# A change to a kernel

A Trainium2 kernel in raw Bass. Each change is traced through the code before it is run; then its result is given, and at the end why.

## The inputs

From the reference program:

~~~python
D_MODEL = 1024
BATCH = 1
SEQ = 256
DEPTH = 2
N_MIXERS = 4
ROPE_THETA = 500000.0
NORM_EPS = 1e-6
QBLK = 128
NEG_INF = -1e30
POS_BIG = 1e30
D_FF = ((-(-8 * D_MODEL // 3) + 255) // 256) * 256
NSA_HEAD_DIM = 64
NSA_HEADS = D_MODEL // NSA_HEAD_DIM
NSA_KV_HEADS = 4
CMP_LEN = 32
CMP_STRIDE = 16
CMP_HIDDEN = 4 * NSA_HEAD_DIM
SEL_LEN = 64
SEL_TOP = 16
NSA_WIN = 512
MLA_HEADS = 16
MLA_NOPE = 64
MLA_ROPE = 32
MLA_V = 64
MLA_Q_LORA = 768
MLA_KV_LORA = 256
SWA_HEADS = 16
SWA_KV_HEADS = 2
SWA_HEAD_DIM = 64
SWA_WIN = 128
DIFF_HEAD_DIM = 64
DIFF_HEADS = D_MODEL // (2 * DIFF_HEAD_DIM)
kernel_name = "hybrid_nsa_mla_swa_diff_interleaved"
~~~

The reference program's inputs, by name, type and shape:

~~~text
x: float32 [1, 256, 1024]
positions: int32 [1, 256]
ln_mix_pre: float32 [2, 1024]
ln_mix_post: float32 [2, 1024]
ln_ffn_pre: float32 [2, 1024]
ln_ffn_post: float32 [2, 1024]
ffn_w_gate: float32 [2, 1024, 2816]
ffn_w_up: float32 [2, 1024, 2816]
ffn_w_down: float32 [2, 2816, 1024]
nsa_w_in: float32 [1, 1024, 2608]
nsa_cmp_pe_k: float32 [1, 32, 64]
nsa_cmp_w1_k: float32 [1, 2048, 256]
nsa_cmp_w2_k: float32 [1, 256, 64]
nsa_cmp_pe_v: float32 [1, 32, 64]
nsa_cmp_w1_v: float32 [1, 2048, 256]
nsa_cmp_w2_v: float32 [1, 256, 64]
nsa_w_out: float32 [1, 1024, 1024]
mla_w_in: float32 [1, 1024, 1056]
mla_q_norm: float32 [1, 768]
mla_kv_norm: float32 [1, 256]
mla_w_q_up: float32 [1, 768, 1536]
mla_w_kv_up: float32 [1, 256, 2048]
mla_w_out: float32 [1, 1024, 1024]
swa_w_in: float32 [0, 1024, 1280]
swa_sinks: float32 [0, 16]
swa_w_out: float32 [0, 1024, 1024]
diff_w_in: float32 [0, 1024, 3072]
diff_lam_q1: float32 [0, 64]
diff_lam_k1: float32 [0, 64]
diff_lam_q2: float32 [0, 64]
diff_lam_k2: float32 [0, 64]
diff_subln: float32 [0, 128]
diff_w_out: float32 [0, 1024, 1024]
~~~

## The kernel

This version passes the check below. Parts that the changes do not touch are left out, as marked.

~~~python
import math
from contextlib import ExitStack
import concourse.bass as bass
from concourse import mybir
from concourse.alu_op_type import AluOpType as ALU
F32 = mybir.dt.float32
F32R = mybir.dt.float32r
I32 = mybir.dt.int32
ACT = mybir.ActivationFunctionType
AX = mybir.AxisListType
P = 128
SEQ, D, F = 256, 1024, 2816
T = SEQ // P
KC = D // P
EPS = 1e-6
NEG = -1e30
HD = 64
HEADS = 16
QUAD = 4
TURNS = HEADS // QUAD
UNITS = T * QUAD
KVW = 256
CMP_STRIDE, CMP_LEN = 16, 32
NCMP = SEQ // CMP_STRIDE - 1
CROWS = QUAD * NCMP
CK = CMP_LEN * HD // P
GATES = 3 * HEADS
NOPE, ROPE = 64, 32
DK = NOPE + ROPE
QLAT, KVLAT = 768, 256
QC, KVC = QLAT // P, KVLAT // P
FB = 256
STEPS = F // FB
SLOT = 2048
NSA_LINKS, MLA_LINKS = 29, 15
SEL_SCALE = HD ** -0.5
MLA_SCALE = DK ** -0.5
TWO_PI = 2 * math.pi
ROUND = 1.5 * 2.0 ** 23
def two_pi_parts():
    parts, rest = [], TWO_PI
    for _ in range(3):
        unit = 2.0 ** (math.floor(math.log2(rest)) - 7)
        part = math.floor(rest / unit) * unit
# ... lines 45 to 55 left out
MLA_IN = FFN0 + 3 * STEPS
# ... lines 57 to 61 left out
class Tally:
    def __init__(self, eng, sem):
        self.eng, self.sem, self.n, self.turn, self.per = eng, sem, 0, None, 0
    def link(self, ins):
        ins.then_inc(self.sem, 1)
        self.n += 1
        self.eng.wait_ge(self.sem, self.n if self.turn is None else self.turn * self.per + self.n)
    def enter(self, turn, per):
        self.turn, self.per, self.at = turn, per, self.n
# ... lines 71 to 73 left out
def trunk(nc, x, positions, inv_freq, gains, lat_gain, nsa_w_in, pe_k, pe_v, w1_k, w1_v, w2_k, w2_v, nsa_w_out,
          mla_w_in, w_q_up, w_kv_up, mla_w_out, w_gate_up, w_down, out):
    with ExitStack() as ctx:
        def sb(name, shape, dt=F32):
            return ctx.enter_context(nc.sbuf_tensor(name, shape, dt))
        sems = {}
        def sem(name):
            if name not in sems:
                sems[name] = ctx.enter_context(nc.semaphore(name))
            return sems[name]
        raw = [sb(f"raw{i}", [P, SLOT]) for i in range(3)]
        w_hi = [sb(f"w_hi{i}", [P, SLOT], F32R) for i in range(3)]
        w_lo = [sb(f"w_lo{i}", [P, SLOT], F32R) for i in range(3)]
        act_hi = sb("act_hi", [P, KC, SEQ], F32R)
        act_lo = sb("act_lo", [P, KC, SEQ], F32R)
        h = sb("h", [P, T, D])
        u = sb("u", [P, T, D])
        gain = sb("gain", [P, 4, D])
        stats = sb("stats", [P, 64])
        ident = sb("ident", [P, P])
        mask = sb("mask", [P, SEQ])
# ... lines 95 to 98 left out
        eps = sb("eps", [P, 1])
        warm = sb("warm", [P, 1])
        hidT_hi = sb("hidT_hi", [P, 2, SEQ], F32R)
        hidT_lo = sb("hidT_lo", [P, 2, SEQ], F32R)
        qs = sb("qs", [P, T, QUAD * DK])
        qT = sb("qT", [P, QUAD, SEQ])
        s_sb = sb("s_sb", [P, 2, 512])
        pT = sb("pT", [P, 2, 512])
        silu = pT[:, 0, :].rearrange("p (t n) -> p t n", t=T)
        hid = pT[:, 1, :].rearrange("p (t n) -> p t n", t=T)
        smax = sb("smax", [P, 2, 2])
        nmax = sb("nmax", [P, 2, 2])
        waited = sb("waited", [P, 1])
        rsum = sb("rsum", [P, T, QUAD, 3])
        fac = sb("fac", [P, T, QUAD, 3])
        lat_g = sb("lat_g", [P, D])
        o_tmp = lat_g[:, 0:3 * KVW].rearrange("p (b n) -> p b n", b=3)
        big = sb("big", [P, 12288])
        def carve(sizes):
            at, parts = 0, []
            for n in sizes:
                parts.append(big[:, at:at + n])
                at += n
            assert at <= 12288, at
            return parts
        kvc_, ks_, kT_, vs_, kc2_, vc2_, blkf_, w2_, vbd_, cs_, hidc_, hidcT_, small_ = carve(
            [T * 1024, T * 512, QUAD * 512, T * 512, 4 * SEQ, 4 * SEQ, CK * CROWS, 2 * 2 * HD, TURNS * KVW, T * 64,
             2 * 256, 2 * CROWS + 2 * TURNS * CROWS, 448])
        kvc = kvc_.rearrange("p (t n) -> p t n", t=T)
        kstage = ks_.rearrange("p (t n) -> p t n", t=T)
        kT = kT_.rearrange("p (g n) -> p g n", g=QUAD)
        vsw = vs_.rearrange("p (t b n) -> p t b n", t=T, b=2)
        c2T = [a.rearrange("p (g s) -> p g s", g=4) for a in (kc2_, vc2_)]
        blkf = blkf_
        w2 = w2_.rearrange("p (v c n) -> p v c n", v=2, c=2)
        vbd = vbd_.rearrange("p (g n) -> p g n", g=TURNS)
        cs = cs_.rearrange("p (t n) -> p t n", t=T)
        hidc = hidc_.rearrange("p (v n) -> p v n", v=2)
        hidcT = hidcT_[:, 0:2 * CROWS].rearrange("p (c n) -> p c n", c=2)
        hidcT_rep = hidcT_[:, 2 * CROWS:].rearrange("p (c g i n) -> p c g i n", c=2, g=TURNS, i=QUAD)
        kcs, kcT, cT = small_[:, 0:64], small_[:, 64:124], small_[:, 128:256]
        gates = small_[:, 256:256 + T * GATES].rearrange("p (t n) -> p t n", t=T)
        peT = small_[:, 352:384].rearrange("p (v c) -> p v c", v=2)
        cmax = small_[:, 384:388]
        blk_hi = sb("blk_hi", [P, CK, CROWS], F32R)
        blk_lo = sb("blk_lo", [P, CK, CROWS], F32R)
        cmask = sb("cmask", [P, T, NCMP])
        anyvalid = sb("anyvalid", [P, T])
        blockmask = sb("blockmask", [P, QUAD])
        lat_, mk_, mkT_, mv_ = carve([T * (D + ROPE), T * QUAD * DK, QUAD * SEQ, T * HEADS * HD])
        lat = lat_.rearrange("p (t n) -> p t n", t=T)
        mk = mk_.rearrange("p (t i n) -> p t i n", t=T, i=QUAD)
        mkT = mkT_.rearrange("p (i s) -> p i s", i=QUAD)
        mv = mv_.rearrange("p (t n) -> p t n", t=T)
        pos_i = sb("pos_i", [P, T + 1], I32)
# ... lines 154 to 160 stand in the diff
        loaded = [sem(f"slot{i}_loaded") for i in range(3)]
        hi_ready, lo_ready, weights_used = sem("hi_ready"), sem("lo_ready"), sem("weights_used")
        def at(n, turn, more):
            return n + more if turn is None else turn * 3 + (n + more)
        def split_hi(act, n, width, turn=None):
            s = n % 3
            act.wait_ge(loaded[s], 16 * (n // 3 + 1) if turn is None else turn * 16 + 16 * (n // 3 + 1))
            if n >= 3:
                act.wait_ge(weights_used, at(n, turn, -2))
            act.activation(w_hi[s][:, 0:width], raw[s][:, 0:width], ACT.Copy).then_inc(hi_ready, 1)
        def split_lo(dve, n, width, turn=None):
            s = n % 3
            dve.wait_ge(hi_ready, at(n, turn, 1))
            dve.tensor_tensor(w_lo[s][:, 0:width], raw[s][:, 0:width], w_hi[s][:, 0:width].bitcast(F32),
                              ALU.subtract).then_inc(lo_ready, 1)
# ... lines 176 to 180 left out
        def take(pe, n, turn=None):
            pe.wait_ge(lo_ready, at(n, turn, 1))
        def product(pe, dst, a_hi, a_lo, b_hi, b_lo, start, stop):
            pe.matmul(dst, a_lo, b_hi, start=start, stop=False)
            pe.matmul(dst, a_hi, b_lo, start=False, stop=False)
            return pe.matmul(dst, a_hi, b_hi, start=False, stop=stop)
        def project(pe, n, dst, chunks, width, first=0, total=KC, base=0, ts=range(T), done=True):
            s = n % 3
            for c in range(chunks):
                for t in ts:
                    tok = slice(t * P, (t + 1) * P)
                    k = first + c
                    last = product(pe, dst[t], act_hi[:, base + k, tok], act_lo[:, base + k, tok],
                                   w_hi[s][:, c * width:(c + 1) * width], w_lo[s][:, c * width:(c + 1) * width],
                                   k == 0, k == total - 1)
            if done:
                last.then_inc(weights_used, 1)
            return last
        def project_wide(pe, n, stat_hi, stat_lo, first, start, stop, last_of=None):
            s = n % 3
            for t in range(T):
                for c in range(2):
                    for half in range(2):
                        lo = c * D + half * 512
# ... lines 205 to 209 left out
            last.then_inc(weights_used, 1)
        def wait_used(eng, n, turn=None):
            eng.wait_ge(weights_used, at(n, turn, 1))
# ... lines 213 to 215 left out
        squares = s_sb[:, 0, :]
        def root(tally, s, t, k, name):
            act = tally.eng
            tally.link(act.activation(stat(s, t, k + 2), stat(s, t, k), ACT.Copy, scale=1.0 / D, bias=EPS))
            act.activation(stat(s, t, k + 3), stat(s, t, k + 1), ACT.Sqrt, scale=1.0 / D,
                           bias=stat(s, t, k + 2)).then_inc(sem(f"{name}{s}"), 1)
        def pre_root(tally, s, t):
            act = tally.eng
            for half in range(2):
# ... lines 225 to 228 left out
                tally.link(act.activation(squares, h[:, t, half * 512:(half + 1) * 512], ACT.Square,
                                          accum_out=stat(s, t, half)))
            root(tally, s, t, 0, "pre_root")
        def post_root(tally, s, t, n):
# ... lines 233 to 237 left out
            for half in range(2):
# ... lines 239 to 243 left out
                ins = act.activation(squares, bank[4 + 2 * t + half][:], ACT.Square, accum_out=stat(s, t, 4 + half))
                if t == 0 and half == 0:
                    ins.then_inc(sem(f"half_squared{s}"), 1)
                    act.wait_ge(sem(f"half_squared{s}"), 1)
                else:
                    tally.link(ins)
# ... lines 250 to 255 left out
        def gained(dve, s, t, n):
# ... lines 257 to 259 left out
                wait_used(dve, n)
            g = (2 * s + 1) % 4
            wait_gain(dve, 2 * s + 1)
            for half in ((1, 0) if t == 0 else (0, 1)):
                if t == 0 and half == 0:
                    dve.wait_ge(sem(f"half_squared{s}"), 1)
                cols = slice(half * 512, (half + 1) * 512)
                dve.tensor_tensor(u[:, t, cols], bank[4 + 2 * t + half][:], gain[:, g, cols],
# ... lines 268 to 274 stand in the diff
            inverted[0] += 1
            tally.link(dve.tensor_scalar(mean, total, 1.0 / width, rest, ALU.mult, ALU.add))
# ... lines 277 to 283 stand in the diff
            invert(tally, stat(s, t, 7), stat(s, t, 5), D, stat(s, t, 6))
            dve.wait_ge(sem(f"gained{s}"), 2 * t + 2)
            for half in range(2):
                cols = slice(half * 512, (half + 1) * 512)
                dve.scalar_tensor_tensor(h[:, t, cols], u[:, t, cols], stat(s, t, 7), h[:, t, cols],
                                         ALU.mult, ALU.add).then_inc(sem(f"h_ready{s}"), 1)
        def pre_norm(tally, s, t):
            dve = tally.eng
            dve.wait_ge(sem(f"pre_root{s}"), t + 1)
            invert(tally, stat(s, t, 3), stat(s, t, 1), D, stat(s, t, 2))
            wait_gain(dve, 2 * s)
            for half in range(2):
                cols = slice(half * 512, (half + 1) * 512)
                dve.scalar_tensor_tensor(u[:, t, cols], h[:, t, cols], stat(s, t, 3), gain[:, 2 * s % 4, cols],
                                         ALU.mult, ALU.mult).then_inc(sem(f"u_ready{s}"), 1)
        def warm_root(act):
            act.activation(warm[:], eps[:], ACT.Sqrt)
        def boundary_act(tally, s, n):
# ... lines 302 to 305 left out
            turn_act(tally.eng, f"u{s + 1}", 0)
            pre_root(tally, s + 1, 1)
            turn_act(tally.eng, f"u{s + 1}", 1)
        def boundary_dve(tally, s, n):
# ... lines 310 to 314 left out
            turn_dve(tally.eng, f"u{s + 1}", 0)
            pre_norm(tally, s + 1, 1)
            turn_dve(tally.eng, f"u{s + 1}", 1)
        def turn_pe(pe, name, src, t, halves=range(2), ready=None):
            for b in halves:
                if ready is not None:
                    pe.wait_ge(sem(ready), 2 * t + b + 1)
                for c in range(4):
                    k = 4 * b + c
                    last = pe.transpose(bank[2 * t + b][:, c * P:(c + 1) * P], src(t, k), ident[:])
                last.then_inc(sem(f"{name}_turned"), 1)
        def act_part(a, t, b):
            return a[:, 4 * b:4 * b + 4, t * P:(t + 1) * P]
        def turn_act(act, name, t):
            for b in range(2):
                act.wait_ge(sem(f"{name}_turned"), 2 * t + b + 1)
                act.activation(act_part(act_hi, t, b), bank[2 * t + b][:].rearrange("p (c n) -> p c n", c=4),
                               ACT.Copy).then_inc(sem(f"{name}_hi"), 1)
        def turn_dve(dve, name, t):
            for b in range(2):
# ... lines 335 to 344 stand in the diff
            for m in shape:
                n *= m
            def tmp(k):
                rows_ = view.shape[0]
                a = rope_tmp[0:rows_, k, 0:n]
                if len(shape) == 3:
                    return a.rearrange("p (a b c) -> p a b c", a=shape[0], b=shape[1])
                if len(shape) == 2:
                    return a.rearrange("p (a b) -> p a b", a=shape[0])
                return a
            x1, x2 = view[..., 0:half], view[..., half:2 * half]
            tally.link(dve.tensor_tensor(tmp(0), x1, c, ALU.mult))
            tally.link(dve.tensor_tensor(tmp(1), x2, s, ALU.mult))
            tally.link(dve.tensor_tensor(tmp(2), x2, c, ALU.mult))
            tally.link(dve.tensor_tensor(tmp(3), x1, s, ALU.mult))
            tally.link(dve.tensor_tensor(x1, tmp(0), tmp(1), ALU.subtract))
            ins = dve.tensor_tensor(x2, tmp(2), tmp(3), ALU.add)
            if last_sem is None:
                tally.link(ins)
            else:
                ins.then_inc(last_sem, 1)
# ... lines 366 to 370 left out
        def _(sp):
            def load(n, src, turn=None):
                s = n % 3
                if n >= 3:
                    sp.wait_ge(lo_ready, at(n, turn, -2))
                chunks, width = src.shape[1], src.shape[2]
                dst = raw[s][:, 0:chunks * width].rearrange("p (c n) -> p c n", c=chunks)
                sp.dma_start(dst, src).then_inc(loaded[s], 16)
# ... lines 379 to 393 left out
            sp.dma_start(gain[:, 0, :], gains[0:1, :].to_broadcast([P, D])).then_inc(sem("first_gain_loaded"), 16)
# ... lines 395 to 432 left out
        def _(pool):
            pool.memset(eps[:], EPS).then_inc(sem("eps"), 1)
            pool.dma_start(pos_i[:], positions).then_inc(sem("pos_loaded"), 16)
            pool.dma_start(invf[:], inv_freq.to_broadcast([P, 16])).then_inc(sem("pos_loaded"), 16)
            pool.memset(ident[:], 0.0).then_inc(sem("ident0"), 1)
            pool.wait_ge(sem("ident0"), 1)
            pool.affine_select(out=ident[:], in_=ident[:], compare_op=ALU.not_equal, fill=1.0, base=0,
                               pattern=[[-1, P]], channel_multiplier=1).then_inc(sem("ident"), 1)
# ... lines 441 to 454 left out
            for t in range(T):
                base = t * P - (CMP_LEN - 1)
# ... lines 457 to 471 left out
            for i, used in enumerate(("u_ready0", "h_ready0", "u_ready1", "h_ready1")):
# ... lines 473 to 476 left out
                if i == 1:
                    pool.dma_start(lat_g[:], lat_gain.to_broadcast([P, D])).then_inc(sem("lat_gain_loaded"), 16)
            split_lo_on_pool(pool, FFN1 + 1)
        @block.tensor
        def _(pe):
            def project_rows(n, dst, chunks, width, total=KC, base=0, firsts=None):
                for t in range(T):
                    first = 0
                    for k, c in enumerate(chunks):
                        if t == 0:
                            take(pe, n + k)
                        last = project(pe, n + k, dst, c, width, first, total, base, [t], done=False)
                        first += c
                last.then_inc(weights_used, len(chunks))
                return last
# ... lines 492 to 517 left out
            def first_block(s, n):
# ... lines 519 to 522 left out
                for t in range(T):
                    for k in range(KC):
# ... lines 525 to 530 left out
                        i, c, tok = (n + k // 4) % 3, k % 4, slice(t * P, (t + 1) * P)
# ... lines 532 to 534 left out
                        if t == 1 and c == 3:
                            last.then_inc(weights_used, 1)
                    if t == 0:
                        turn_half(1, 1)
            def attend(m, turn, fill, opening=False):
# ... lines 540 to 581 left out
                def cmp_turn(t):
                    pe.transpose(bank[5][0:CROWS, 64:64 + P], cs[:, t, 0:CROWS], ident[:]).then_inc(sem("cmp_turned"), 1)
# ... lines 584 to 624 left out
            def wait_queries(m, turn):
                pe.wait_ge(sem(f"{m}_roped"), turn + 1)
                if m == "mla":
                    pe.wait_ge(sem("mla_kv_out"), (turn + 1) * 2 * T)
# ... lines 629 to 641 left out
            pe.wait_ge(sem("ident"), 1)
# ... lines 643 to 649 left out
            for v in range(2):
                for t in range(T):
                    for g in range(4):
                        src = kvc[:, t, (v * 4 + g) * 2 * HD:(v * 4 + g + 1) * 2 * HD]
# ... lines 654 to 658 left out
            pe.wait_ge(sem("blk_lo"), 1)
            pe.wait_ge(sem("c2T_v"), 2)
            def compress(v, n, dst):
                for half in range(2):
# ... lines 663 to 668 left out
                    last.then_inc(weights_used, 1)
# ... lines 670 to 672 left out
            for b in range(2):
                for t in range(T):
                    for g in range(QUAD):
                        lo = b * KVW + g * HD
# ... lines 677 to 680 left out
            pe.wait_ge(sem("blk_lo"), 2)
# ... lines 682 to 709 left out
            pe.transpose(bank[5][0:HD, 0:CROWS], kcs[0:CROWS, :], ident[0:CROWS, 0:CROWS]).then_inc(sem("kcmp_turned"), 1)
# ... lines 711 to 713 left out
            def q_fill(first, turn):
                def fill(n):
                    if n >= 4:
                        return
                    t, part = divmod(n, 2)
                    for k in range(4 * part, 4 * part + 4):
                        tile, c = divmod(k, 3)
                        if t == 0 and c == 0:
                            take(pe, first + tile, turn)
                        i, tok, cols = (first + tile) % 3, slice(t * P, (t + 1) * P), slice(c * KVW, (c + 1) * KVW)
                        last = product(pe, bank[6][:, t * KVW:(t + 1) * KVW], act_hi[:, k, tok], act_lo[:, k, tok],
                                       w_hi[i][:, cols], w_lo[i][:, cols], k == 0, k == KC - 1)
                    if n == 3:
                        last.then_inc(weights_used, 3)
                return fill
            attend("nsa", 0, None, opening=True)
            with pe.Fori(0, TURNS - 2) as turn:
                attend("nsa", turn, q_fill(NSA_Q1, turn))
            attend("nsa", TURNS - 2, q_fill(NSA_Q1 + 3 * (TURNS - 2), None))
            attend("nsa", TURNS - 1, None)
            def output(n, m, s):
                for t in range(T):
                    pe.wait_ge(sem(f"{m}_out"), T * (TURNS - 1) + t + 2)
                    turn_pe(pe, f"o{s}", u_chunk, t)
                pe.wait_ge(sem(f"o{s}_lo"), 2 * T)
                for k in range(4):
                    take(pe, n + k)
                    project_wide(pe, n + k, act_hi, act_lo, 2 * k, k == 0, k == 3, last_of=s if k == 3 else None)
# ... lines 742 to 754 stand in the diff
                project(pe, n + k, [bank[5][:, 0:QUAD * DK], bank[6][:, 0:QUAD * DK]], 3, QUAD * DK, 3 * k, QC)
            def up_kv(n, to, turn=None):
                take(pe, n + 2, turn)
                pe.wait_ge(sem("mla_q_out"), to * T + T)
                project(pe, n + 2, [bank[5][:], bank[6][:]], KVC, 512, 0, KVC, QC)
            up_q(MLA_UP0, 0)
            up_q(MLA_UP0, 1)
            up_kv(MLA_UP0, 0)
            wait_queries("mla", 0)
            turn_queries("mla")
            def up_fill(first, turn, to):
                def fill(n):
                    if n < 3:
                        for k in (2 * n, 2 * n + 1):
                            tile, c = divmod(k, 3)
                            if c == 0:
                                take(pe, first + tile, turn)
                            up_part(first + tile, QUAD * DK, c, 3 * tile, QC, 0, c == 2)
                    elif n < 5:
                        if n == 3:
                            take(pe, first + 2, turn)
                            pe.wait_ge(sem("mla_q_out"), to * T + T)
                        up_part(first + 2, 512, n - 3, 0, KVC, QC, n == 4)
                return fill
            def up_part(n, width, c, first, total, base, done):
                for t in range(T):
                    i, k, tok, cols = n % 3, first + c, slice(t * P, (t + 1) * P), slice(c * width, (c + 1) * width)
                    last = product(pe, bank[5 + t][:, 0:width], act_hi[:, base + k, tok], act_lo[:, base + k, tok],
                                   w_hi[i][:, cols], w_lo[i][:, cols], k == 0, k == total - 1)
                if done:
                    last.then_inc(weights_used, 1)
            attend("mla", 0, None, opening=True)
            with pe.Fori(0, TURNS - 2) as turn:
                attend("mla", turn, up_fill(MLA_UP1, turn, turn + 1))
            attend("mla", TURNS - 2, up_fill(MLA_UP1 + 3 * (TURNS - 2), None, TURNS - 1))
            attend("mla", TURNS - 1, None)
            output(MLA_OUT, "mla", 2)
            ffn(FFN1, 3)
        @block.scalar
        def _(act):
            chain = Tally(act, sem("act_chain"))
            def copy(dst, src):
                return act.activation(dst, src, ACT.Copy)
            def output_norm_ffn(m, s, w_tiles, ffn_tiles):
                for t in range(T):
                    turn_act(act, f"o{s}", t)
# ... lines 801 to 805 left out
            def ffn(base, s):
# ... lines 807 to 810 left out
                def hidden_hi(j):
                    act.wait_ge(sem(f"hidden_turned{s}"), j + 1)
                    copy(hidT_hi[:].rearrange("p c s -> p (c s)"), bank[2][:]).then_inc(sem(f"hiddenT_hi{s}"), 1)
                gated(0, base + 1)
# ... lines 815 to 821 left out
            def attend(m, turn, last, first=None, loop_turn=None, splits=None):
                nsa = m == "nsa"
                branches = 2 if nsa else 1
                scale = SEL_SCALE if nsa else MLA_SCALE
                def exps(n):
# ... lines 827 to 829 left out
                    for b in range(branches):
                        v = s_sb[:, n % 2, b * keys:(b + 1) * keys]
                        ins = act.activation(v, v, ACT.Exp, bias=nmax[:, n % 2, b:b + 1], scale=scale,
                                             accum_out=rsum[:, t, i, b + 1:b + 2])
                    ins.then_inc(sem(f"{m}_exp"), 1)
# ... lines 835 to 838 left out
                def probs(n):
                    t = n // QUAD
                    width = branches * (t + 1) * P
                    act.wait_ge(sem(f"{m}_turned"), turn * UNITS + n + 1)
                    copy(pT[:, n % 2, 0:width], bank[2 + n % 2][:, 0:width]).then_inc(sem(f"{m}_probsT"), 1)
                def cmp_probs(t):
                    act.wait_ge(sem("cmp_turned"), turn * T + t + 1)
                    copy(cT[0:CROWS, :], bank[5][0:CROWS, 64:64 + P]).then_inc(sem("cmp_probsT"), 1)
                exps(0)
                exps(1)
                for n in range(UNITS):
# ... lines 850 to 858 left out
                    if not last:
                        if n == (3 if nsa else 2):
                            q_out(m, turn + 1, first + (2 if nsa else 1), loop_turn)
                        if not nsa and n == 4:
                            kv_out(turn + 1, first + 2, loop_turn)
                        if n in (4, 5):
                            splits(n - 4)
                        if n == 6:
                            queries_out(m, turn + 1)
                            splits(2)
            def q_out(m, to, n, turn=None):
                wait_used(act, n, turn)
                if m == "nsa":
                    for t in range(T):
# ... lines 873 to 886 stand in the diff
                for k in range(per):
                    t = k % T
                    act.wait_ge(sem(f"{m}_q_turned"), to * per + k + 1)
                    dst, src = (qT, bank[(0, 6 if m == "nsa" else 4)[t]]) if k < T else (mkT, bank[5 + t])
                    copy(dst[0:r, :, t * P:(t + 1) * P], src[0:r, :].rearrange("p (i s) -> p i s", i=QUAD)) \
                        .then_inc(sem(f"{m}_qT"), 1)
            act.wait_ge(sem("eps"), 1)
            warm_root(act)
            pre_root(chain, 0, 0)
            turn_act(act, "u0", 0)
# ... lines 897 to 900 left out
            turn_act(act, "u0", 1)
# ... lines 902 to 906 left out
            for t in range(T):
                copy(kvc[:, t, :].rearrange("p (g r n) -> p g r n", g=8, r=2),
                     bank[t][:].rearrange("p (g n) -> p g n", g=8).unsqueeze(2).to_broadcast([P, 8, 2, HD])) \
                    .then_inc(sem("kvc_out"), 1)
            split_hi(act, 4, SLOT)
            def ksv_out(b):
                wait_used(act, NSA_KV + 2 * b + 1)
                for t in range(T):
                    src = bank[2 * b + t]
                    copy(kstage[:, t, (b - 1) * KVW:b * KVW], src[:, 0:KVW]).then_inc(sem("ksv_out"), 1)
                    copy(vsw[:, t, b - 1, :], src[:, KVW:]).then_inc(sem("ksv_out"), 1)
# ... lines 918 to 920 left out
            for t in range(T):
                act.wait_ge(sem("c_turned"), t + 1)
                src = bank[6 + t][:].rearrange("p (g s) -> p g s", g=4)
                copy(c2T[0][0:HD, :, t * P:(t + 1) * P], src[0:HD]).then_inc(sem("c2T_k_half"), 1)
# ... lines 925 to 929 left out
            copy(blk_hi[:].rearrange("p c n -> p (c n)"), blkf).then_inc(sem("blk_hi"), 1)
# ... lines 931 to 939 left out
            copy(blk_hi[:].rearrange("p c n -> p (c n)"), blkf).then_inc(sem("blk_hi"), 1)
# ... lines 941 to 953 left out
            split_hi(act, 13, 2 * KVW)
            act.activation(hidc[0:CROWS, 1, :], bank[7][0:CROWS, 0:256], ACT.Gelu_apprx_tanh) \
# ... lines 956 to 958 left out
            for c in range(2):
                src = bank[3][:, c * 64:c * 64 + CROWS].rearrange("p (g n) -> p g n", g=TURNS)
                copy(hidcT_rep[:, c], src.unsqueeze(2).to_broadcast([P, TURNS, QUAD, NCMP])) \
                    .then_inc(sem("hidcT_out"), 1)
            split_hi(act, NSA_Q1, 3 * KVW)
            queries_out("nsa", 0)
            act.wait_ge(sem("kcmp_turned"), 1)
            copy(kcT[0:HD, :], bank[5][0:HD, 0:CROWS]).then_inc(sem("kcT_out"), 1)
            split_hi(act, NSA_Q1 + 1, 3 * KVW)
            split_hi(act, NSA_Q1 + 2, 2 * KVW)
            with act.Fori(0, TURNS - 2) as turn:
                attend("nsa", turn, False, NSA_Q1, turn,
                       lambda k: split_hi(act, NSA_Q1 + 3 + k, (3, 3, 2)[k] * KVW, turn))
            attend("nsa", TURNS - 2, False, NSA_Q1 + 3 * (TURNS - 2), None,
                   lambda k: split_hi(act, NSA_OUT + k, SLOT))
            attend("nsa", TURNS - 1, True)
            output_norm_ffn("nsa", 0, NSA_OUT, FFN0)
            hidden_hi = ffn(FFN0, 1)
            split_hi(act, MLA_IN, SLOT)
            hidden_hi(STEPS - 1)
            split_hi(act, MLA_IN + 1, SLOT)
# ... lines 980 to 1009 stand in the diff
            kv_out(0, MLA_UP0 + 2)
            split_hi(act, MLA_UP1 + 1, widths[1])
            queries_out("mla", 0)
            split_hi(act, MLA_UP1 + 2, widths[2])
            with act.Fori(0, TURNS - 2) as turn:
                attend("mla", turn, False, MLA_UP1, turn, lambda k: split_hi(act, MLA_UP1 + 3 + k, widths[k], turn))
            attend("mla", TURNS - 2, False, MLA_UP1 + 3 * (TURNS - 2), None,
                   lambda k: split_hi(act, MLA_OUT + k, SLOT))
            attend("mla", TURNS - 1, True)
# ... lines 1019 to 1024 left out
        def _(dve):
            chain = Tally(dve, sem("dve_chain"))
            def output_norm_ffn(s, w_tiles, ffn_tiles):
                for t in range(T):
                    turn_dve(dve, f"o{s}", t)
# ... lines 1030 to 1034 left out
            def ffn(base, s):
# ... lines 1036 to 1053 left out
            def attend(m, turn, last, splits=None, opening=False):
                nsa = m == "nsa"
                branches = 2 if nsa else 1
                scale = SEL_SCALE if nsa else MLA_SCALE
                def masked(n, turn=turn):
# ... lines 1059 to 1062 left out
                    for b in range(branches):
                        ins = dve.tensor_tensor_reduce(s_sb[:, n % 2, b * keys:(b + 1) * keys],
# ... lines 1065 to 1068 left out
                    dve.tensor_scalar(nmax[:, n % 2, 0:branches], smax[:, n % 2, 0:branches], -scale, None,
                                      ALU.mult).then_inc(sem(f"{m}_masked"), 1)
# ... lines 1071 to 1078 left out
                def out(t):
# ... lines 1080 to 1088 left out
                    if not nsa:
                        chain.link(dve.reciprocal(fac[:, t, :, 1], rsum[:, t, :, 1]))
                        values_done()
                        dve.tensor_tensor(dst, by_head(o[:, 0:KVW]), factor(1), ALU.mult).then_inc(sem("mla_out"), 1)
# ... lines 1093 to 1134 left out
            def rotate(m, to):
                dve.wait_ge(sem(f"{m}_q_out"), to * T + T)
# ... lines 1137 to 1166 left out
            dve.tensor_scalar(a1, a2, -1.0, math.pi / 2, ALU.mult, ALU.add).then_inc(sem("angles"), 1)
# ... lines 1168 to 1171 left out
            def block_sum(v):
                src = c2T[v]
                starts = src[:, :, 0:CMP_STRIDE * NCMP].rearrange("p g (n l) -> p l g n", l=CMP_STRIDE)
                for half in range(2):
                    part = src[:, :, CMP_STRIDE * half:CMP_STRIDE * (half + NCMP)] \
# ... lines 1177 to 1179 left out
                    ins = dve.tensor_tensor(dst, part, pe_, ALU.add)
                ins.then_inc(sem("blk_sum"), 1)
            def block_lo(v):
                dve.wait_ge(sem("blk_hi"), v + 1)
                dve.tensor_tensor(blk_lo[:].rearrange("p c n -> p (c n)"), blkf,
                                  blk_hi[:].rearrange("p c n -> p (c n)").bitcast(F32), ALU.subtract) \
                    .then_inc(sem("blk_lo"), 1)
# ... lines 1187 to 1191 left out
            for t in range(T):
                dve.wait_ge(sem("c_turned"), T + t + 1)
                src = bank[t][:].rearrange("p (g s) -> p g s", g=4)
# ... lines 1195 to 1226 left out
            chain.link(dve.tensor_copy(kcs[0:CROWS, :], bank[4][0:CROWS, 0:HD]))
            rope(chain, kcs[0:CROWS, :], 8, cos[0:CROWS, T, 0:16:2], sin[0:CROWS, T, 0:16:2], [8], sem("kcmp_roped"))
            dve.wait_ge(sem("vcmp_done"), 1)
            dve.wait_ge(sem("masks"), 2 * T + 2)
            for g in range(TURNS):
                ins = dve.tensor_tensor(
                    vbd[0:CROWS, g, :].rearrange("p (i n) -> p i n", i=QUAD),
                    bank[7][0:CROWS, g * HD:(g + 1) * HD].unsqueeze(1).to_broadcast([CROWS, QUAD, HD]),
                    blockmask[0:CROWS, :].unsqueeze(2).to_broadcast([CROWS, QUAD, HD]), ALU.mult)
            ins.then_inc(sem("nsa_out"), 1)
            dve.wait_ge(sem("masks"), 2 * T + 2)
            attend("nsa", 0, False, opening=True)
            split_lo(dve, NSA_Q1 + 1, 3 * KVW)
            split_lo(dve, NSA_Q1 + 2, 2 * KVW)
            with dve.Fori(0, TURNS - 2) as turn:
                chain.enter(turn, NSA_LINKS)
                attend("nsa", turn, False, lambda k: split_lo(dve, NSA_Q1 + 3 + k, (3, 3, 2)[k] * KVW, turn))
            chain.leave(TURNS - 2)
            attend("nsa", TURNS - 2, False, lambda k: split_lo(dve, NSA_OUT + k, SLOT))
            attend("nsa", TURNS - 1, True)
            output_norm_ffn(0, NSA_OUT, FFN0)
            hidden_lo = ffn(FFN0, 1)
            split_lo(dve, MLA_IN, SLOT)
            hidden_lo(STEPS - 1)
            boundary_dve(chain, 1, FFN0 + 3 * STEPS - 1)
# ... lines 1252 to 1270 stand in the diff
                                      lat[:, t, D:D + ROPE].unsqueeze(1).to_broadcast([P, QUAD, ROPE]))
            ins.then_inc(sem("mla_out"), 1)
# ... lines 1273 to 1279 stand in the diff
            split_lo(dve, MLA_UP1 + 1, widths[1])
            attend("mla", 0, False, opening=True)
            split_lo(dve, MLA_UP1 + 2, widths[2])
            with dve.Fori(0, TURNS - 2) as turn:
                chain.enter(turn, MLA_LINKS)
                attend("mla", turn, False, lambda k: split_lo(dve, MLA_UP1 + 3 + k, widths[k], turn))
            chain.leave(TURNS - 2)
            attend("mla", TURNS - 2, False, lambda k: split_lo(dve, MLA_OUT + k, SLOT))
            attend("mla", TURNS - 1, True)
# ... lines 1289 to 1294 left out
def kernel(x, positions, ln_mix_pre, ln_mix_post, ln_ffn_pre, ln_ffn_post, ffn_w_gate, ffn_w_up, ffn_w_down,
# ... lines 1296 to 1304 left out
    gate_up = stacked([np.asarray(w).reshape(layers, D, STEPS, FB) for w in (ffn_w_gate, ffn_w_up)], 3)
# ... lines 1306 to 1332 left out
~~~

## The check

Each version is built for the chip and then run in the instruction-level simulator with its race detector on. The run must end, and the outputs must be finite and agree with the reference within bounds. A version can fail by a data race, a semaphore race, a deadlock, NaN or inf, wrong values, a read of memory that it has not written, or a refusal by the build. The simulator fills memory that was never written with NaN and refuses most reads of bytes that still belong to an earlier tile.

## Change 1, to the kernel above

~~~diff
--- before.py
+++ after.py
@@ -154,7 +154,7 @@
         pos_f = sb("pos_f", [P, T + 1])
         invf = sb("invf", [P, 16])
         ang = sb("ang", [P, 3, (T + 1) * 16])
-        lstats = sb("lstats", [P, 8])
+        lstats = sb("lstats", [P, 12])
         bank = [ctx.enter_context(nc.psum_tensor(f"bank{i}", [P, 512], F32)) for i in range(8)]
         def rows(w, c0, n, cols):
             return w[c0 * P:(c0 + n) * P, cols].rearrange("(c p) n -> p c n", p=P)
@@ -268,7 +268,7 @@
                                   ALU.mult).then_inc(sem(f"gained{s}"), 1)
         newton = sb("newton", [P, 2])
         inverted = [0]
-        def invert(tally, root_, total, width, rest=EPS):
+        def invert(tally, root_, total, width, rest=EPS, done=None):
             dve = tally.eng
             mean, b = newton[:, 0:1], newton[:, 1:2]
             dve.reciprocal(root_, root_).then_inc(sem("inverted"), 1)
@@ -277,7 +277,11 @@
             dve.wait_ge(sem("inverted"), inverted[0])
             tally.link(dve.scalar_tensor_tensor(b, root_, mean, root_, ALU.mult, ALU.mult))
             tally.link(dve.tensor_scalar(b, b, -0.5, 1.5, ALU.mult, ALU.add))
-            tally.link(dve.tensor_tensor(root_, root_, b, ALU.mult))
+            ins = dve.tensor_tensor(root_, root_, b, ALU.mult)
+            if done is None:
+                tally.link(ins)
+            else:
+                ins.then_inc(done, 1)
         def post_norm(tally, s, t):
             dve = tally.eng
             dve.wait_ge(sem(f"post_root{s}"), t + 1)
@@ -335,10 +339,12 @@
                 dve.wait_ge(sem(f"{name}_hi"), 2 * t + b + 1)
                 dve.tensor_tensor(act_part(act_lo, t, b), bank[2 * t + b][:].rearrange("p (c n) -> p c n", c=4),
                                   act_part(act_hi, t, b).bitcast(F32), ALU.subtract).then_inc(sem(f"{name}_lo"), 1)
+        def lat_bank(t, b):
+            return bank[5 + t if b == 0 else (7, 0)[t]]
+        def lat_root(t, part):
+            return lstats[:, 6 + 2 * t + part:7 + 2 * t + part]
         def u_chunk(t, k):
             return u[:, t, k * P:(k + 1) * P]
-        def lat_chunk(t, k):
-            return lat[:, t, k * P:(k + 1) * P]
         def rope(tally, view, half, c, s, shape, last_sem=None):
             dve = tally.eng
             n = 1
@@ -742,13 +748,26 @@
             output(NSA_OUT, "nsa", 0)
             ffn(FFN0, 1)
             first_block(2, MLA_IN)
-            for half in range(2):
-                take(pe, MLA_IN + 2 + half)
-                project(pe, MLA_IN + 2 + half, [bank[2][:], bank[3][:]], 4, 512, 4 * half)
-            project_rows(MLA_IN + 4, [bank[4][:, t * ROPE:(t + 1) * ROPE] for t in range(T)], [KC], ROPE)
-            for t in range(T):
-                pe.wait_ge(sem("lat_ready"), t + 1)
-                turn_pe(pe, "lat", lat_chunk, t)
+            def turn_latents(t, b):
+                pe.wait_ge(sem("lat_ready"), 2 * b + t + 1)
+                for c in range(4):
+                    last = pe.transpose(lat_bank(t, b)[:, c * P:(c + 1) * P], lat[:, t, (4 * b + c) * P:(4 * b + c + 1) * P],
+                                        ident[:])
+                last.then_inc(sem("lat_turned"), 1)
+            def rotary_key(t):
+                return project(pe, MLA_IN + 4, [bank[4][:, a * ROPE:(a + 1) * ROPE] for a in range(T)], KC, ROPE, ts=[t],
+                               done=t == T - 1)
+            take(pe, MLA_IN + 2)
+            project(pe, MLA_IN + 2, [bank[2][:], bank[3][:]], 4, 512, 0)
+            for t in range(T):
+                turn_latents(t, 0)
+            take(pe, MLA_IN + 3)
+            project(pe, MLA_IN + 3, [bank[2][:], bank[3][:]], 4, 512, 4)
+            take(pe, MLA_IN + 4)
+            rotary_key(0)
+            for t in range(T):
+                turn_latents(t, 1)
+            rotary_key(1)
             pe.wait_ge(sem("lat_lo"), 2 * T)
             def up_q(n, k, turn=None):
                 take(pe, n + k, turn)
@@ -873,14 +892,16 @@
                         copy(qs[:, t, 0:KVW], bank[6][:, t * KVW:(t + 1) * KVW]).then_inc(sem("nsa_q_out"), 1)
                 else:
                     for t in range(T):
-                        copy(qs[:, t, :], bank[5 + t][:, 0:QUAD * DK]).then_inc(sem("mla_q_out"), 1)
+                        act.activation(qs[:, t, :], bank[5 + t][:, 0:QUAD * DK], ACT.Copy,
+                                       scale=lat_root(t, 0)).then_inc(sem("mla_q_out"), 1)
             def kv_out(to, n, turn=None):
                 wait_used(act, n, turn)
                 for t in range(T):
                     src = bank[5 + t][:].rearrange("p (i n) -> p i n", i=QUAD)
-                    copy(mk[:, t, :, 0:NOPE], src[:, :, 0:NOPE]).then_inc(sem("mla_kv_out"), 1)
-                    copy(mv[:, t, bass.ds(to * KVW, KVW)].rearrange("p (i n) -> p i n", i=QUAD), src[:, :, NOPE:]) \
-                        .then_inc(sem("mla_kv_out"), 1)
+                    act.activation(mk[:, t, :, 0:NOPE], src[:, :, 0:NOPE], ACT.Copy,
+                                   scale=lat_root(t, 1)).then_inc(sem("mla_kv_out"), 1)
+                    act.activation(mv[:, t, bass.ds(to * KVW, KVW)].rearrange("p (i n) -> p i n", i=QUAD),
+                                   src[:, :, NOPE:], ACT.Copy, scale=lat_root(t, 1)).then_inc(sem("mla_kv_out"), 1)
             def queries_out(m, to):
                 per = T if m == "nsa" else 2 * T
                 r = HD if m == "nsa" else DK
@@ -980,30 +1001,41 @@
             boundary_act(chain, 1, FFN0 + 3 * STEPS - 1)
             split_hi(act, MLA_IN + 2, SLOT)
             split_hi(act, MLA_IN + 3, SLOT)
+            def lat_squares(k, t, src):
+                return act.activation(squares[:, 0:src.shape[1]], src, ACT.Square,
+                                      accum_out=lstats[:, 3 * t + k:3 * t + k + 1])
+            def latents_hi(t, b):
+                act.wait_ge(sem("lat_turned"), 2 * b + t + 1)
+                copy(act_part(act_hi, t, b), lat_bank(t, b)[:].rearrange("p (c n) -> p c n", c=4)) \
+                    .then_inc(sem("lat_hi"), 1)
             wait_used(act, MLA_IN + 1)
             for t in range(T):
-                copy(lat[:, t, 0:512], bank[t][:]).then_inc(sem("lat_out"), 1)
+                lat_squares(0, t, bank[t][:]).then_inc(sem("lat_squared"), 1)
+                act.wait_ge(sem("lat_squared"), t + 1)
             split_hi(act, MLA_IN + 4, KC * ROPE)
+            for t in range(T):
+                latents_hi(t, 0)
             wait_used(act, MLA_IN + 3)
             for t in range(T):
-                copy(lat[:, t, 512:1024], bank[2 + t][:]).then_inc(sem("lat_out"), 1)
+                chain.link(lat_squares(1, t, bank[2 + t][:, 0:QLAT - 512]))
+                lat_squares(2, t, bank[2 + t][:, QLAT - 512:]).then_inc(sem("lat_squared"), 1)
+                act.wait_ge(sem("lat_squared"), T + t + 1)
             split_hi(act, MLA_UP0, 3 * QUAD * DK)
-            act.wait_ge(sem("eps"), 1)
-            for t in range(T):
-                act.wait_ge(sem("lat_out"), 3 + t)
-                for part, (lo, hi) in enumerate(((0, QLAT), (QLAT, D))):
-                    k = 2 * t + part
-                    chain.link(act.activation(u[:, t, lo:hi], lat[:, t, lo:hi], ACT.Square,
-                                              accum_out=lstats[:, k:k + 1]))
-                    act.activation(lstats[:, 4 + k:5 + k], lstats[:, k:k + 1], ACT.Sqrt, scale=1.0 / (hi - lo),
-                                   bias=eps[:, 0:1]).then_inc(sem("lat_roots"), 1)
+            for t in range(T):
+                latents_hi(t, 1)
             wait_used(act, MLA_IN + 4)
             copy(lat[:, :, D:D + ROPE], bank[4][:, 0:T * ROPE].rearrange("p (t n) -> p t n", t=T)) \
                 .then_inc(sem("lat_out"), 1)
             split_hi(act, MLA_UP0 + 1, 3 * QUAD * DK)
             split_hi(act, MLA_UP0 + 2, KVC * 512)
             for t in range(T):
-                turn_act(act, "lat", t)
+                chain.link(act.activation(lstats[:, 10 + t:11 + t], lstats[:, 3 * t:3 * t + 1], ACT.Copy,
+                                          scale=1.0 / QLAT, bias=EPS))
+                act.activation(lat_root(t, 0), lstats[:, 3 * t + 1:3 * t + 2], ACT.Sqrt, scale=1.0 / QLAT,
+                               bias=lstats[:, 10 + t:11 + t]).then_inc(sem("lat_roots"), 1)
+                act.activation(lat_root(t, 1), lstats[:, 3 * t + 2:3 * t + 3], ACT.Sqrt, scale=1.0 / KVLAT,
+                               bias=eps[:]).then_inc(sem("lat_roots"), 1)
+            act.wait_ge(sem("lat_inverted"), 2 * T)
             widths = (3 * QUAD * DK, 3 * QUAD * DK, KVC * 512)
             q_out("mla", 0, MLA_UP0 + 1)
             split_hi(act, MLA_UP1, widths[0])
@@ -1252,19 +1284,26 @@
             wait_pool_split(dve, MLA_IN + 1)
             split_lo(dve, MLA_IN + 2, SLOT)
             split_lo(dve, MLA_IN + 3, SLOT)
+            dve.wait_ge(sem("lat_gain_loaded"), 16)
+            def latents_gained(t, b):
+                dve.wait_ge(sem("lat_squared"), 2 * b + t + 1)
+                dve.tensor_tensor(lat[:, t, 512 * b:512 * (b + 1)], bank[2 * b + t][:], lat_g[:, 512 * b:512 * (b + 1)],
+                                  ALU.mult).then_inc(sem("lat_ready"), 1)
+            def latents_lo(t, b):
+                dve.wait_ge(sem("lat_hi"), 2 * b + t + 1)
+                dve.tensor_tensor(act_part(act_lo, t, b), lat_bank(t, b)[:].rearrange("p (c n) -> p c n", c=4),
+                                  act_part(act_hi, t, b).bitcast(F32), ALU.subtract).then_inc(sem("lat_lo"), 1)
+            for t in range(T):
+                latents_gained(t, 0)
             split_lo(dve, MLA_IN + 4, KC * ROPE)
+            for t in range(T):
+                latents_lo(t, 0)
+            for t in range(T):
+                latents_gained(t, 1)
             split_lo(dve, MLA_UP0, 3 * QUAD * DK)
-            dve.wait_ge(sem("lat_gain_loaded"), 16)
-            for t in range(T):
-                dve.wait_ge(sem("lat_roots"), 2 * t + 2)
-                for part, (lo, hi) in enumerate(((0, QLAT), (QLAT, D))):
-                    root_ = lstats[:, 4 + 2 * t + part:5 + 2 * t + part]
-                    invert(chain, root_, lstats[:, 2 * t + part:2 * t + part + 1], hi - lo)
-                    ins = dve.scalar_tensor_tensor(lat[:, t, lo:hi], lat[:, t, lo:hi],
-                                                   root_, lat_g[:, lo:hi],
-                                                   ALU.mult, ALU.mult)
-                ins.then_inc(sem("lat_ready"), 1)
-            dve.wait_ge(sem("lat_out"), 5)
+            for t in range(T):
+                latents_lo(t, 1)
+            dve.wait_ge(sem("lat_out"), 1)
             rope(chain, lat[:, :, D:D + ROPE], 16, cos[:, 0:T, :], sin[:, 0:T, :], [T, 16])
             for t in range(T):
                 ins = dve.tensor_copy(mk[:, t, :, NOPE:],
@@ -1273,7 +1312,10 @@
             split_lo(dve, MLA_UP0 + 1, 3 * QUAD * DK)
             split_lo(dve, MLA_UP0 + 2, KVC * 512)
             for t in range(T):
-                turn_dve(dve, "lat", t)
+                for part, width in enumerate((QLAT, KVLAT)):
+                    dve.wait_ge(sem("lat_roots"), 2 * t + part + 1)
+                    invert(chain, lat_root(t, part), lstats[:, 3 * t + 1 + part:3 * t + 2 + part], width,
+                           lstats[:, 10 + t:11 + t] if part == 0 else EPS, sem("lat_inverted"))
             rotate("mla", 0)
             widths = (3 * QUAD * DK, 3 * QUAD * DK, KVC * 512)
             split_lo(dve, MLA_UP1, widths[0])
~~~

### Trace

1. Hunks in order.
 - `lstats` grows from [P,8] to [P,12].
 - `invert` gains `done`; its last multiply may increment `lat_inverted` instead of linking.
 - `lat_bank(t,b)` (banks 5, 6, 7, 0), `lat_root` (lstats 6..9); `lat_chunk` removed.
 - PE: the MLA_IN+2..4 projections are interleaved with `turn_latents`; the rotary key is split by token tile into bank 4.
 - ACT: `q_out`/`kv_out` apply `scale=lat_root(...)`.
 - ACT: squares taken straight from PSUM, `latents_hi` into `act_hi`, roots moved later, wait on `lat_inverted`.
 - DVE: `latents_gained`, `latents_lo`, wait on `lat_gain_loaded` moved up, `lat_out` target 5 becomes 1.
 - DVE: inversions replace `turn_dve`.

2. `lstats` columns: sums at `3*t+k` are 0..5, roots at `6+2*t+part` are 6..9, partial means at `10+t` are 10..11. All 12 fit and none overlap. Sum 0 covers latent columns 0..511, sum 1 bank columns 0..255, which is 512..767, and sum 2 768..1023. So 768 and 256 match QLAT and KVLAT.

3. Does `lat_squared` count correctly? ACT increments once for each t in the first pass (1, 2) and on `lat_squares(2, t, ...)` in the second (3, 4). ACT waits t+1 and then T+t+1, giving 1, 2, 3, 4. DVE waits `2 * b + t + 1`, giving 1, 2, 3, 4. The k=1 sum is linked before k=2 overwrites `squares`. It agrees.

4. Roots: ACT links lstats 10+t, then increments `lat_roots` for part 0 and part 1, giving 1..4; DVE waits `2 * t + part + 1`. The last multiply of each inversion increments `lat_inverted`, and ACT waits for `2 * T` = 4 before `q_out`, so the new scale operand is written before it is read. The unlinked multiply still reads `b`; the next write of `b` follows a link of the later `mean` instruction on the same queue, and VectorE is a strict FIFO by the Trainium skill's PSUM page. The part 0 rest is an AP with an immediate multiplier, the same operand mix as `stat(s, t, 6)`.

5. Banks: `turn_latents(t,0)` writes banks 5 and 6, and waits on `lat_ready`, which DVE raises after its own earlier reads of those banks in `gained` and after ACT's `lat_squared`. `turn_latents(t,1)` writes bank 7 for t=0 and bank 0 for t=1. Bank 0's last readers are ACT `lat_squares(0,0,...)` and DVE `latents_gained(0,0)`, both before `lat_ready` 3. Banks 2 and 3 stay open between tiles MLA_IN+2 and +3, and no transpose lands there. Bank 4 takes two sequential groups; the second `first_mm` clears bits, not the finished data (the Trainium skill's PSUM page). These close.

6. Is there a cycle? `turn_latents(0,0)` needs `lat_ready` 1, from `lat_squared` 1, from `wait_used(act, MLA_IN + 1)`, which `first_block` satisfies. `turn_latents(0,1)` needs `lat_squared` 3, after `wait_used(act, MLA_IN + 3)`, which `project(pe, MLA_IN + 3, ...)` satisfies earlier on PE. `latents_hi(t,0)` needs `lat_turned` 1 and 2, which PE reaches before tile +3. `wait_used(act, MLA_IN + 4)` needs only `rotary_key(1)`, preceded by `lat_ready` 4 from DVE, which waits on `lat_hi` 2 and `lat_squared` 4. No cycle shows.

7. Who still needs the old contents of `act_hi` and `act_lo`? `latents_hi(t,b)` copies to `act_part(act_hi, t, b)`, which is `a[:, 4 * b:4 * b + 4, t * P:(t + 1) * P]`. For t=0, b=0 that is chunks 0..3, tokens 0..127. Until then this region holds the transposed `u`, the activation operand of every MLA_IN tile.

8. Tile MLA_IN+2 reads chunks 0..3 and precedes the turns, so its reads are safe. Tile MLA_IN+3 uses `first=4`, hence chunks 4..7, disjoint from the b=0 overwrite. Tile MLA_IN+4 is `project(pe, MLA_IN + 4, ..., KC, ROPE, ts=[t], ...)` with first=0, base=0: c runs 0..7, and the operand is `act_hi[:, base + k, tok]` for k = 0..7.

9. So `rotary_key(0)` reads `act_hi[:, 0, 0:128]` on its first trip, k=3 on a middle trip, k=7 last. PE has already issued `last.then_inc(sem("lat_turned"), 1)` from `turn_latents(0, 0)`. ACT needs only `lat_turned` 1 to write chunks 0..3 of those tokens.

10. Could a wait order the two? The waits on PE between are `take(pe, MLA_IN + 3)` and `take(pe, MLA_IN + 4)`, both on `lo_ready`. The latter needs MLA_IN+5, from `split_lo(dve, MLA_IN + 4, ...)`, which depends on `split_hi(act, MLA_IN + 4, ...)`. ACT issues that split before `latents_hi`, and DVE before `latents_lo`. So PE learns nothing of the overwrite. In the other direction, ACT's `latents_hi(t, 0)` waits solely on `lat_turned`, raised before `rotary_key`; its next `weights_used` wait, for MLA_IN+3, comes later in the queue. No edge exists either way. DVE's `latents_lo(0,0)` on `act_lo` has the same exposure.

11. `rotary_key(1)` is worse in value. It follows `lat_ready` 3 and 4, which DVE raises only after `latents_lo(t,0)` for both t. Chunks 0..3 of tokens 128..255 therefore hold latents, not `u`, on every schedule. Chunks 4..7 of that token tile are also exposed to `latents_hi(1,1)`, released by `lat_turned` 4, which precedes `rotary_key(1)`. The old code ran the whole rotary projection before any latent transpose.

12. Weighing: the counters, banks and scaling close. The rotary projection shares `act_hi`/`act_lo` chunks 0..3 with unordered ACT and DVE writes, certain by the printed waits. The wrong rotary key values follow from the same fault, but the unordered accesses of `rotary_key(0)` are met first by the detector. The forecast is a data race on `act_hi` between PE reads and the ACT copy.

Verdict before the run: it fails with a data race (chance of passing: 3 in 100).

### Result

The version failed with a data race.

~~~text
RaceCondition: Single-core race (core 0)
READ(act_lo) without proper synchronization with prior op WRITE(act_lo) which is DVE instruction #548, but this READ is only synchronized with DVE instructions through #547.
Prior Instruction I-4399 : DVE TensorTensor wait:S[lat_hi]>=1 out=[dt.float32r@act_lo_set:[[2048, 128], [256, 4], [1, 128]]] in=[dt.float32@bank5_set:[[512, 128], [1, 512]], dt.float32@act_hi_set:[[2048, 128], [256, 4], [1, 128]]] op=AluOpType.subtract  update:S[lat_lo]++1
Current Instruction I-1760 :  PE Matmult wait:S[lo_ready]>=65 out=[dt.float32@bank4_set:[[512, 128], [1, 32]]] in=[dt.float32r@w_hi1_set:[[2048, 128], [1, 32]], dt.float32r@act_lo_set:[[2048, 128], [1, 128]]] start_tensor_calc=True stop_tensor_calc=False tile_size=(128, 128) tile_position=(0, 0) 
~~~

## Trying a fix

Steps 9 and 10: DVE #548, waiting on `lat_hi` 1, is `latents_lo(0, 0)`; I-1760, waiting on `lo_ready` 65, is `rotary_key(0)` reading `act_lo` chunk 0. Step 11 covers `rotary_key(1)`. Both must precede `turn_latents(t, 0)`, whose `lat_turned` then orders their reads before the writes.

~~~diff
--- before.py
+++ after.py
@@ -757,16 +757,15 @@
             def rotary_key(t):
                 return project(pe, MLA_IN + 4, [bank[4][:, a * ROPE:(a + 1) * ROPE] for a in range(T)], KC, ROPE, ts=[t],
-                               done=t == T - 1)
+                               done=False)
             take(pe, MLA_IN + 2)
             project(pe, MLA_IN + 2, [bank[2][:], bank[3][:]], 4, 512, 0)
+            take(pe, MLA_IN + 4)
+            for t in range(T):
+                rotary_key(t)
             for t in range(T):
                 turn_latents(t, 0)
-            take(pe, MLA_IN + 3)
-            project(pe, MLA_IN + 3, [bank[2][:], bank[3][:]], 4, 512, 4)
-            take(pe, MLA_IN + 4)
-            rotary_key(0)
+            project(pe, MLA_IN + 3, [bank[2][:], bank[3][:]], 4, 512, 4, done=False).then_inc(weights_used, 2)
             for t in range(T):
                 turn_latents(t, 1)
-            rotary_key(1)
             pe.wait_ge(sem("lat_lo"), 2 * T)
             def up_q(n, k, turn=None):
~~~

Every read of chunks 0..3 now precedes the turns that release their overwriting, and tile MLA_IN+3 reads chunks 4..7 before the second turns. Tile MLA_IN+4 is split without needing tile MLA_IN+2 or MLA_IN+3 used, so no cycle appears. `weights_used` stays in tile order because MLA_IN+3 adds 2 after both tiles. Remaining risks are a hidden fault in the per-partition `scale` operands or in left-out lines; they look smaller than the cured race. Chance of passing: 84 in 100.

The patched version passed the check.

The run confirms the cure: both rotary passes precede the first latent turns, whose `lat_turned` releases the overwriting. It does not test the new count or placement singly, and nothing was run on a chip. The interleaving of rotary work with the turns is given up; the first turns still precede tile MLA_IN+3. "Both must precede" is too strong: `latents_hi` and `latents_lo` writing a buffer of their own would also serve.

## Why change 1 failed

The rule, from the code and the race report: a wait on a count orders its reader only after what preceded the counted increments; another engine may overwrite bytes only when it is ordered, here by a signal, after the last read of their old contents. Before the change, `lat_turned` was such a signal for the rotary reads.

A chip would be harmed (not run): by the code, `rotary_key(1)` reads latents in place of `u` on any schedule.

The trace in hindsight. The forecast of a data race was right. Steps 8 to 10 decided it: tile MLA_IN+4 reads chunks 0..7, and the wait for its split does not cover the overwrite; step 10 also named `latents_lo(0,0)` on `act_lo`.

Step 7 is too wide if "operand of every MLA_IN tile" is read of the region: tile MLA_IN+3 uses `first=4`, chunks 4..7, as step 8 says.
Step 12's forecast of the report is false in "a data race on `act_hi` between PE reads and the ACT copy": the report names `act_lo`, written by the DVE subtract, though the accesses to `act_hi` are unordered too.
Step 10 is false in "The waits on PE between are" the two `take` calls: `turn_latents(1, 0)` also waits there for `lat_ready` 2, which DVE raises before `latents_lo`, so the conclusion stands.

The failing run stopped before the value fault of step 11. The patched version removes it, since both rotary passes read `u` before any latent turn. Step 6's `first_block` rests partly on left-out lines. The patched version keeps the scaling and banks of steps 4 and 5, and its run ends.

To carry over. When a read moves behind a step that lets its operand's bytes be overwritten, list every chunk the read still needs and find what holds each overwriting engine back until the read is done.
